# Two-layer network of mixers, feed-forward blocks, sparse attention, recurrence and routed experts

A Trainium2 kernel in Tile, and a series of changes to it. Each change is traced through the code, then its result is given.

The kernel keeps the 512 × 1024 activations transposed in one SBUF tile `xT` and runs the stages of `ALL` on it in turn. Most weights arrive by DMA in tiles of the shared three-buffer tag `raw`, where `rawtile` caches a 256-column slice for later readers, and `split` and `parts` turn operands into a high and a low float32r half that `mm3` multiplies in three matmuls. In `mixer` the eight tile pairs of `xs` feed the projections of four attention heads, a Fourier branch and a pooling branch, and the eight results in `ys` go through `w_out` back into `xT`. Matmuls write PSUM tags `mm`, `at`, `tr` and `ms` with 3, 3, 1 and 1 buffers, and the Scalar and Vector engines evacuate them. The framework derives waits from the tile accesses, and a tile returns its slot after its last accessor.

## The inputs

The reference program's inputs, by name, type and shape:

~~~text
x: float32 [1, 512, 1024]
ffn1_norm: float32 [2, 1024]
ffn1_w_gate: float32 [2, 1024, 2816]
ffn1_w_up: float32 [2, 1024, 2816]
ffn1_w_down: float32 [2, 2816, 1024]
mix_norm: float32 [2, 1024]
w_in: float32 [2, 1024, 2048]
pool_w: float32 [2, 4, 64, 64]
pool_scale: float32 [2, 256]
fourier_w: float32 [2, 256, 256]
lam_q1: float32 [2, 64]
lam_k1: float32 [2, 64]
lam_q2: float32 [2, 64]
lam_k2: float32 [2, 64]
attn_head_norm: float32 [2, 512]
w_out: float32 [2, 1024, 1024]
ffn2_norm: float32 [2, 1024]
ffn2_w_gate: float32 [2, 1024, 2816]
ffn2_w_up: float32 [2, 1024, 2816]
ffn2_w_down: float32 [2, 2816, 1024]
final_norm: float32 [1024]
c_2: float32 [1, 1024]
ada_w_2: float32 [2, 2, 1024, 3072]
ada_b_2: float32 [2, 2, 3072]
norm_g_2: float32 [2, 2, 1024]
rel_bias_2: float32 [32, 16]
nsa_w_in_2: float32 [1, 1024, 2608]
nsa_q_gain_2: float32 [1, 64]
nsa_k_gain_2: float32 [1, 3, 64]
nsa_cmp_pe_2: float32 [1, 2, 32, 64]
nsa_cmp_w1_2: float32 [1, 2, 2048, 64]
nsa_cmp_w2_2: float32 [1, 2, 64, 64]
nsa_w_out_2: float32 [1, 1024, 1024]
hgrn_w_in_2: float32 [1, 1024, 4096]
hgrn_lower_bounds_2: float32 [2, 1024]
hgrn_out_gain_2: float32 [1, 128]
hgrn_w_out_2: float32 [1, 1024, 1024]
moe_router_group_2: float32 [2, 1024, 4]
moe_router_expert_2: float32 [2, 1024, 16]
moe_w1_2: float32 [2, 16, 1024, 512]
moe_w3_2: float32 [2, 16, 1024, 512]
moe_w2_2: float32 [2, 16, 512, 1024]
~~~

## The kernel

This version passes the check below. Parts that the changes do not touch are left out, as marked.

~~~python
import math
from contextlib import ExitStack
import numpy as np
import concourse.bass as bass
import concourse.tile as tile
from concourse import mybir
from concourse.masks import make_identity
F32 = mybir.dt.float32
F32R = mybir.dt.float32r
I32 = mybir.dt.int32
AF = mybir.ActivationFunctionType
OP = mybir.AluOpType
AX = mybir.AxisListType
PSUM = bass.MemoryType.PSUM
P = 128
T = 512
D = 1024
KD = D // P
FF = 2816
EPS = 1e-6
DEPTH = 2
NB2 = 24
MRAW = 7
def constants():
# ... lines 25 to 35 left out
    for g, w in enumerate((2, 4, 8, 16)):
        left = w // 2
        right = w - 1 - left
        cnt = np.minimum(n + right + 1, T) - np.maximum(n - left, 0)
        inv[g // 2, 64 * (g % 2):64 * (g % 2) + 64] = (1.0 / cnt)[None]
    y = np.arange(7 * P)
    dist = -np.abs(np.arange(P)[:, None] - (y[None, :] - 3 * P))
    z = np.arange(5 * P)
    d = z - (P - 1)
# ... lines 45 to 52 left out
    for b in (16, 8, 4, 2, 1):
        sm.append((i32[:, None] // (2 * b) == i32[None] // (2 * b)) & (i32[:, None] % (2 * b) < b) & (i32[None] % (2 * b) >= b))
    sm.append(i32[:, None] == i32[None])
    scan = np.ones((P, T))
    scan[:, ::P] = 0.0
    t = np.arange(P)
    tok = t[:, None] + P * np.arange(4)[None]
    out = {
        "k_tri": t[:, None] < t[None],
        "k_e128": np.tile(P * np.arange(32), (P, 1)),
        "k_tok": np.concatenate([tok, tok + T], 1) - 2047,
        "k_iota": np.tile(n, (P, 1)),
        "k_lvl": np.tile(np.stack(sm, 1), (4, 1, 1)),
# ... lines 66 to 68 left out
        "k_dft64": ccs,
        "k_inv": inv,
        "k_dist": dist,
    }
    return {k: np.ascontiguousarray(v, dtype=np.float32) for k, v in out.items()}
class Net:
    def __init__(self, tc, ctx, a):
        self.tc, self.nc, self.a = tc, tc.nc, a
        self.ctx = ctx
        self.sb = ctx.enter_context(tc.tile_pool(name="sb", bufs=1))
        self.ps = ctx.enter_context(tc.tile_pool(name="ps", bufs=1, space=PSUM))
        self.dram = ctx.enter_context(tc.tile_pool(name="dram", bufs=1, space=bass.MemoryType.DRAM))
        self.n = 0
        self.raw = {}
        self.routers, self.mods, self.yd, self.ahead = {}, {}, [], False
    def t(self, tag, shape=(P, T), dt=F32, bufs=1, pool=None):
        self.n += 1
        return (pool or self.sb).tile(list(shape), dt, tag=tag, name=f"{tag}_{self.n}", bufs=bufs)
    def p(self, tag, shape=(P, T)):
        self.n += 1
        bufs = {"mm": 3, "at": 3, "tr": 1, "ms": 1}[tag]
        return self.ps.tile(list(shape), F32, tag=tag, name=f"{tag}_{self.n}", bufs=bufs)
    def setup(self, x):
        nc, a = self.nc, self.a
        self.rows = []
        for i in range(4):
            if i % 2 == 0:
                r2 = self.t("raw", (P, 2048), bufs=3)
            self.rows.append(r2[:, (i % 2) * D:(i % 2) * D + D])
            nc.sync.dma_start(self.rows[i], x[i * P:i * P + P, :])
        self.ident = self.t("ident", (P, P))
        make_identity(nc, self.ident)
        self.ones = self.t("ones", (P, P))
        nc.vector.memset(self.ones, 1.0)
        self.omean = self.t("omean", (P, 1))
        nc.vector.memset(self.omean, 1.0 / D)
        self.ohead = self.t("ohead", (P, 1))
        nc.vector.memset(self.ohead, 1.0 / P)
        self.ohalf = self.t("ohalf", (P, 2))
        nc.vector.memset(self.ohalf, 0.0)
        for g in range(2):
            nc.vector.memset(self.ohalf[64 * g:64 * g + 64, g:g + 1], 1.0 / 64)
        self.seg = self.t("seg", (P, 16))
        nc.vector.memset(self.seg, 1.0)
        nc.vector.memset(self.seg[:, ::4], 0.0)
        self.omean64 = self.t("omean64", (64, 64))
        nc.vector.memset(self.omean64, 1.0 / 64)
        self.col_at, self.stacks = {}, []
        self.put_layers("ffn1_norm")
        self.flush()
    def setup_rest(self):
        a, put = self.a, self.put
        for name in ("mix_norm", "ffn2_norm", "pool_scale", "attn_head_norm"):
            self.put_layers(name)
        put("final_norm", a["final_norm"])
        put("norm_g", a["norm_g_2"].rearrange("l s d -> (l s d)"))
        self.flush()
        put("c", a["c_2"].rearrange("b d -> (b d)"))
        put("ada_b", a["ada_b_2"].rearrange("l s d -> (l s d)"))
        put("out_gain", a["hgrn_out_gain_2"][0])
        put("bounds", a["hgrn_lower_bounds_2"].rearrange("l d -> (l d)"))
        self.flush()
        put("pe", a["nsa_cmp_pe_2"][0].rearrange("s i d -> (s i d)"))
        for name, ap in (("q_gain", a["nsa_q_gain_2"][0]), ("ks_gain", a["nsa_k_gain_2"][0, 1]),
                         ("kw_gain", a["nsa_k_gain_2"][0, 2]), ("kc_gain", a["nsa_k_gain_2"][0, 0])):
            put(name, ap, twice=True)
        self.flush()
    def put_layers(self, name):
        ap = self.a[name]
        self.put(name, ap.rearrange("l d -> (l d)"))
        i, at = self.col_at[name]
        for l in range(DEPTH):
            self.col_at[name, l] = i, at + l * ap.shape[1] // P
    def put(self, name, ap, twice=False):
        nc = self.nc
        if not self.stacks or self.stacks[-1][2]:
            t = self.t("rows", (P, P), bufs=2)
            nc.vector.memset(t, 0.0)
            self.stacks.append([t, 0, False])
        t, at, _ = self.stacks[-1]
        if twice:
            n = 1
            for g in range(2):
                nc.sync.dma_start(t[at:at + 1, 64 * g:64 * g + 64], ap.rearrange("(k p) -> k p", k=1))
        else:
            n = ap.shape[0] // P
            nc.sync.dma_start(t[at:at + n, :], ap.rearrange("(k p) -> k p", p=P))
        self.col_at[name] = (len(self.stacks) - 1, at)
        self.stacks[-1][1] += n
    def flush(self):
        nc = self.nc
        t, n, _ = self.stacks[-1]
        pt = self.p("ms")
        nc.tensor.transpose(pt[:, :P], t, self.ident)
        c = self.t(f"cols{len(self.stacks)}", (P, n))
        nc.vector.tensor_copy(c, pt[:, :n])
        self.stacks[-1][2] = c
    def col(self, name, k=0, n=1):
        i, at = self.col_at[name]
        return self.stacks[i][2][:, at + k:at + k + n]
    def rawtile(self, key, ap, kt, cols):
        if key not in self.raw:
            t = self.t("raw", (P, 2048), bufs=3)
            v = t[:, :kt * cols].rearrange("p (k n) -> p k n", k=kt)
            self.nc.sync.dma_start(v, ap.rearrange("(k p) n -> p k n", p=P))
            self.raw[key] = v
        return self.raw[key]
    def split(self, src, kt, cols):
        nc = self.nc
        hi = self.t("hi", (P, 1024), F32R, bufs=3)[:, :kt * cols].rearrange("p (k n) -> p k n", k=kt)
        lo = self.t("lo", (P, 1024), F32R, bufs=3)[:, :kt * cols].rearrange("p (k n) -> p k n", k=kt)
        nc.scalar.activation(hi, src, AF.Copy)
        nc.vector.tensor_tensor(lo, src, hi, op=OP.subtract)
        return hi, lo
    def wcols(self, name, w, c0, k0=0, kt=KD):
        u = c0 // 256 * 256
        n = min(256, w.shape[1] - u)
        r = self.rawtile((name, u, k0), w[k0 * P:(k0 + kt) * P, u:u + n], kt, n)
        m = min(P, w.shape[1] - c0)
        return self.split(r[:, :, c0 - u:c0 - u + m], kt, m)
    def mm3(self, out, lhs, rhs, first=True, last=True):
        nc = self.nc
        n = len(lhs)
        for k in range(n):
            (lh, ll), (rh, rl) = lhs[k], rhs[k]
            nc.tensor.matmul(out, lh, rh, start=first and k == 0, stop=False)
            nc.tensor.matmul(out, lh, rl, start=False, stop=False)
            nc.tensor.matmul(out, ll, rh, start=False, stop=last and k == n - 1)
    def lin_t(self, out, w, xs, first=True, last=True):
        hi, lo = w
        n = hi.shape[1]
        self.mm3(out, [(hi[:, k, :], lo[:, k, :]) for k in range(n)], xs, first, last)
    def stack(self, f, tag, bufs, pool, scale=None):
        nc = self.nc
        d = self.t("dup", (P, 544), bufs=2)[:, :T]
        for j in range(2):
            nc.sync.dma_start(d[64 * j:64 * j + 64, :], f)
        q = self.t(tag, dt=F32R, bufs=bufs, pool=pool)
        nc.scalar.activation(q, d, AF.Copy)
        nc.gpsimd.tensor_tensor(q[64:, :], d[64:, :], q[64:, :], op=OP.subtract)
        return q
    def double(self, fs, tag, bufs, pool):
        nc = self.nc
        n = sum(f.shape[1] for f in fs)
        d = self.t("dup", (P, 544), bufs=2)[:, :n]
        at = 0
# ... lines 215 to 224 left out
    def score(self, out, q, ks, c, last=True):
        for x in range(2):
            self.nc.tensor.matmul(out, q, ks[x][:, c], start=x == 0, stop=last and x == 1)
    def rsqrt(self, out, src, tag, shape):
        nc = self.nc
        v = self.t(tag + "v", shape, bufs=2)
        h = self.t(tag + "h", shape, bufs=2)
        nc.vector.tensor_scalar(v, src, EPS, None, op0=OP.add)
        nc.vector.tensor_scalar(h.bitcast(I32), v.bitcast(I32), 1, None, op0=OP.arith_shift_right)
        nc.vector.tensor_scalar(out.bitcast(I32), h.bitcast(I32), -1, 0x5F3759DF, op0=OP.mult, op1=OP.add)
        for _ in range(3):
            nc.vector.tensor_tensor(h, out, out, op=OP.mult)
            nc.vector.scalar_tensor_tensor(h, h, -0.5, v, op0=OP.mult, op1=OP.mult)
            nc.vector.scalar_tensor_tensor(out, h, 1.5, out, op0=OP.add, op1=OP.mult)
    def rms_col(self, acc, weight):
        nc = self.nc
        pv = self.p("ms")
        for i in range(4):
            nc.tensor.matmul(pv[:, i:i + 1], acc[:, i * P:i * P + P], weight, start=True, stop=True)
        y = self.t("rcol", (P, 4), bufs=3)
        self.rsqrt(y, pv[:, :4], "rs", (P, 4))
        return y
    def rms_row(self, y, copy=True):
        nc = self.nc
        dg = self.t("tmp", bufs=6)
        for i in range(4):
            nc.vector.tensor_scalar(dg[:, i * P:i * P + P], self.ident, y[:, i:i + 1], None, op0=OP.mult)
        pb = self.p("ms")
        nc.tensor.matmul(pb, self.ones, dg, start=True, stop=True)
        if not copy:
            return pb
        rb = self.t("rb", bufs=2)
        nc.vector.tensor_copy(rb, pb)
        return rb
    def rms(self, acc, weight):
        y = self.rms_col(acc, weight)
        return self.rms_row(y), y
    def parts(self, src, scale, tag, bufs):
        nc = self.nc
        hi = self.t(tag + "h", src.shape, F32R, bufs=bufs)
        lo = self.t(tag + "l", src.shape, F32R, bufs=bufs)
        if scale is None:
            nc.scalar.activation(hi, src, AF.Copy)
            nc.vector.tensor_tensor(lo, src, hi, op=OP.subtract)
        else:
            nc.scalar.activation(hi, src, AF.Copy, scale=scale)
            nc.vector.scalar_tensor_tensor(lo, src, scale, hi, op0=OP.mult, op1=OP.subtract)
        return hi, lo
    def sumsq(self):
        return self.sumsqs((None,))[0]
    def sumsqs(self, gains):
        nc = self.nc
        accs = [None] * len(gains)
        for k in range(KD):
            for j, gain in enumerate(gains):
                s = self.t("tmp", bufs=6)
                nc.scalar.activation(s, self.xT[:, k, :], AF.Square, scale=1.0 if gain is None else self.col(gain, k))
                if accs[j] is None:
                    accs[j] = s
                else:
                    m = self.t("tmp", bufs=6)
                    nc.vector.tensor_tensor(m, accs[j], s, op=OP.add)
                    accs[j] = m
        return accs
    def enter(self, gain):
        xs = [self.parts(self.xT[:, k, :], self.col(gain, k), "x", 8) for k in range(KD)]
        rb, rc = self.rms(self.sumsq(), self.omean)
        return xs, rb, rc
    def turn_x(self):
        nc = self.nc
        self.xT = self.t("xT", (P, KD, T))
        for i, r in enumerate(self.rows):
            for h in range(2):
                pt = self.p("mm")
                for k in range(4):
                    c = (4 * h + k) * P
                    nc.tensor.transpose(pt[:, k * P:k * P + P], r[:, c:c + P], self.ident)
                o, pt = self.xT[:, 4 * h:4 * h + 4, i * P:i * P + P], pt.rearrange("p (k t) -> p k t", k=4)
                if h:
                    nc.scalar.activation(o, pt, AF.Copy)
                else:
                    nc.vector.tensor_copy(o, pt)
    def store_x(self, out):
        nc = self.nc
        for i in range(4):
            r = self.t("raw", (P, 2048), bufs=3)[:, :D]
            for h in range(2):
                pt = self.p("mm")
                for k in range(4):
                    nc.tensor.transpose(pt[:, k * P:k * P + P], self.xT[:, 4 * h + k, i * P:i * P + P], self.ident)
                nc.vector.tensor_copy(r[:, h * T:h * T + T], pt)
            nc.sync.dma_start(out[i * P:i * P + P, :], r)
    def ffn(self, l, name, mod=None):
        nc, a = self.nc, self.a
        wg, wu, wd = (a[f"{name}_w_{s}"][l] for s in ("gate", "up", "down"))
        with self.tc.tile_pool(name=f"{name}{l}", bufs=1) as pool:
            bg = iter(())
            if mod is not None:
                bg = self.modulation(*mod, pool)
            xs, rb, _ = self.enter((f"{name}_norm", l))
            for c0, c1 in ((0, 6), (6, 12), (12, 18), (18, 22)):
                acts = []
                for f in range(c0, c1):
                    pg = self.p("mm")
                    self.lin_t(pg, self.wcols((name, l, "g"), wg, f * P), xs)
                    pu = self.p("mm")
                    self.lin_t(pu, self.wcols((name, l, "u"), wu, f * P), xs)
                    g = self.t("g", bufs=2, pool=pool)
                    nc.vector.tensor_tensor(g, pg, rb, op=OP.mult)
                    s = self.t("s", bufs=2, pool=pool)
                    nc.scalar.activation(s, g, AF.Silu)
                    u = self.t("u", bufs=2, pool=pool)
                    nc.vector.tensor_tensor(u, pu, rb, op=OP.mult)
                    nc.vector.tensor_tensor(u, s, u, op=OP.mult)
                    hi = self.t("ah", dt=F32R, bufs=8, pool=pool)
                    lo = self.t("al", dt=F32R, bufs=8, pool=pool)
                    nc.scalar.activation(hi, u, AF.Copy)
                    nc.vector.tensor_tensor(lo, u, hi, op=OP.subtract)
                    acts.append((hi, lo))
                    if "c" not in self.col_at:
                        self.setup_rest()
                    next(bg, None)
                for d in range(KD):
                    next(bg, None)
                    pd = self.p("mm")
                    self.lin_t(pd, self.wcols((name, l, "d"), wd, d * P, c0, c1 - c0), acts)
                    nc.vector.scalar_tensor_tensor(self.xT[:, d, :], pd, 0.5, self.xT[:, d, :],
                                                   op0=OP.mult, op1=OP.add)
            for _ in bg:
                pass
    def lam(self, l, lam_init):
        nc, a = self.nc, self.a
        v = self.t("tmp", bufs=6)[:, :256].rearrange("p (i d) -> p i d", i=4)
        for i, s in enumerate(("lam_q1", "lam_k1", "lam_q2", "lam_k2")):
            src = a[s][l]
            nc.sync.dma_start(v[:, i, :], bass.AP(src.tensor, src.offset, [[0, P], [1, 64]]))
# ... lines 361 to 367 left out
        nc.vector.tensor_tensor(n, e[:, 1:2], e[:, 0:1], op=OP.subtract)
        nc.vector.tensor_scalar(n, n, -lam_init, None, op0=OP.add)
        return n
    def mixer(self, l):
        nc, a = self.nc, self.a
        w = a["w_in"][l]
        lam_init = 0.8 - 0.6 * math.exp(-0.3 * l)
        with self.tc.tile_pool(name=f"mix{l}", bufs=1) as pool:
            xs, rb, rc = self.enter(("mix_norm", l))
            nlam = self.lam(l, lam_init)
            dist = self.t("dist", (P, 7 * P), dt=F32R, pool=pool)
            dr = self.t("raw", (P, 2048), bufs=3)[:, :7 * P]
            nc.sync.dma_start(dr, a["k_dist"])
            nc.scalar.activation(dist, dr, AF.Copy)
            ys = [None] * 8
            v = self.t("v", (P, 4, T), pool=pool)
            heads = []
            for h in range(4):
                qk = []
                for s, c0, sc in (("q", 512, 0.125), ("k", 1024, 1.0)):
                    pt = self.p("mm")
                    self.lin_t(pt, self.wcols(("w_in", l), w, c0 + h * P), xs)
                    f = self.t("tmp", bufs=6)
                    nc.vector.scalar_tensor_tensor(f, pt, sc, rb, op0=OP.mult, op1=OP.mult)
                    for j in range(2):
                        r = slice(64 * j, 64 * j + 64)
                        if s == "q":
                            qk.append(self.stack(f[r], "qs", 4, pool))
                        else:
                            qk.append(self.double([f[r]], "kd", 4, pool))
                heads.append(qk)
                if h == 1:
                    for c in range(2):
                        self.mix_tok(("v", l, c), w, 1536 + 256 * c, xs, rc, v[:, :, 256 * c:256 * c + 256])
                if h == 2:
                    self.pool_mix(l, w, xs, rb, pool, ys)
                if h >= 1:
                    self.diff_head(l, h - 1, heads[h - 1], dist, nlam, pool, v, ys, lam_init)
            f = self.t("f", (P, 4, 256), pool=pool)
            self.mix_tok(("f", l), w, 256, xs, rc, f)
            ys[:2] = [self.parts(y, None, "x", 8) for y in ys[:2]]
            self.diff_head(l, 3, heads[3], dist, nlam, pool, v, ys, lam_init)
            self.fourier(l, f, pool, ys)
            wo = a["w_out"][l]
            for d in range(KD):
                pd = self.p("mm")
                self.lin_t(pd, self.wcols(("w_out", l), wo, d * P), ys)
                nc.vector.tensor_tensor(self.xT[:, d, :], pd, self.xT[:, d, :], op=OP.add)
    def mix_tok(self, key, w, c0, xs, rc, out, scale=1.0):
        nc = self.nc
        n = 256
        r = self.rawtile(key, w[:, c0:c0 + n], KD, n)
        wp = []
        for k in range(0, KD, 4):
            hi, lo = self.split(r[:, k:k + 4, :], 4, n)
            wp += [(hi[:, j, :], lo[:, j, :]) for j in range(4)]
        for i in range(4):
            pt = self.p("mm")
            lhs = [(h[:, i * P:i * P + P], o[:, i * P:i * P + P]) for h, o in xs]
            self.mm3(pt[:, :n], lhs, wp)
            nc.scalar.activation(out[:, i, :], pt[:, :n], AF.Copy, scale=scale if rc is None else rc[:, i:i + 1])
    def diff_head(self, l, h, qk, dist, nlam, pool, v, ys, lam_init):
        nc = self.nc
        slope = 2.0 ** (-8.0 * (h + 1) / 4)
        sid = self.t("sid", (P, P), dt=F32R, bufs=2, pool=pool)
        nc.scalar.activation(sid, self.ident, AF.Copy, scale=slope)
        at = self.t("attnT", (P, 4, T), bufs=1, pool=pool)
        for i in range(4):
            qs = slice(i * P, i * P + P)
            st = self.t("st", (P, 6), bufs=3, pool=pool)
            pr = []
            for j in range(2):
                s = self.p("at")
                self.score(s, qk[j][:, qs], qk[2 + j], slice(0, T), False)
                nc.tensor.matmul(s, sid, dist[:, (3 - i) * P:(3 - i) * P + T], start=False, stop=True)
                nc.vector.tensor_reduce(st[:, j:j + 1], s, axis=AX.X, op=OP.max, negate=True)
                e = self.t("e", bufs=4, pool=pool)
                nc.scalar.activation(e, s, AF.Exp, bias=st[:, j:j + 1], accum_out=st[:, 2 + j:3 + j])
                pr.append(e)
            nc.vector.reciprocal(st[:, 4:6], st[:, 2:4])
            nc.vector.tensor_tensor(st[:, 5:6], st[:, 5:6], nlam, op=OP.mult)
            nc.vector.tensor_scalar(pr[1], pr[1], st[:, 5:6], None, op0=OP.mult)
            nc.vector.scalar_tensor_tensor(pr[0], pr[0], st[:, 4:5], pr[1], op0=OP.mult, op1=OP.add)
            pt = self.p("tr")
            for k in range(4):
                nc.tensor.transpose(pt[:, k * P:k * P + P], pr[0][:, k * P:k * P + P], self.ident)
            nc.scalar.activation(at[:, :, qs], pt.rearrange("p (k t) -> p k t", k=4), AF.Copy)
        po = self.p("ms")
        for k in range(4):
            nc.tensor.matmul(po, v[:, k, h * P:h * P + P], at[:, k, :], start=k == 0, stop=k == 3)
        o = self.t("tmp", bufs=6)
        nc.scalar.activation(o, po, AF.Copy)
        sq = self.t("tmp", bufs=6)
        nc.scalar.activation(sq, o, AF.Square)
        rb = self.rms_row(self.rms_col(sq, self.ohead), False)
        g = self.t("hg", (P, 1), bufs=2, pool=pool)
        nc.vector.tensor_scalar(g, self.col(("attn_head_norm", l), h), 1.0 - lam_init, None, op0=OP.mult)
        nc.vector.scalar_tensor_tensor(o, o, g, rb, op0=OP.mult, op1=OP.mult)
        ys[4 + h] = self.parts(o, None, "x", 8)
    def fourier(self, l, f, pool, ys):
        nc, a = self.nc, self.a
        cs = self.t("ccs", (P, 2, P), pool=pool)
        nc.sync.dma_start(cs, a["k_dft64"].rearrange("s p n -> p s n"))
        fw = self.t("fw", (P, 2, 256), pool=pool)
        nc.sync.dma_start(fw, a["fourier_w"][l].rearrange("(k p) n -> p k n", p=P))
        tabs = []
        for s in range(2):
            r = self.t("raw", (P, 2048), bufs=3).rearrange("p (k n) -> p k n", k=4)
            nc.sync.dma_start(r, a["k_dft"][s].rearrange("(k p) n -> p k n", p=P))
            tabs.append(r)
        yt = []
        for c in range(2):
            py = self.p("ms")
            for s in range(2):
                pa = self.p("mm")
                for k in range(4):
                    nc.tensor.matmul(pa, f[:, k, c * P:c * P + P], tabs[s][:, k, :], start=k == 0, stop=k == 3)
                m = self.t("tmp", bufs=6)
                nc.scalar.activation(m, pa, AF.Copy)
                nc.tensor.matmul(py, cs[:, s, :], m, start=s == 0, stop=s == 1)
            y = self.t("tmp", bufs=6)
            nc.scalar.activation(y, py, AF.Copy)
            yt.append(y)
        for c in range(2):
            po = self.p("ms")
            for k in range(2):
                nc.tensor.matmul(po, fw[:, k, c * P:c * P + P], yt[k], start=k == 0, stop=k == 1)
            ys[2 + c] = self.parts(po, None, "x", 8)
    def pool_mix(self, l, w, xs, rb, pool, ys):
        nc, a = self.nc, self.a
        B = 8
        for c in range(2):
            bd = self.t("pw", (P, P), bufs=2, pool=pool)
            nc.vector.memset(bd, 0.0)
            for g in range(2):
                s = slice(64 * g, 64 * g + 64)
                nc.sync.dma_start(bd[s, s], a["pool_w"][l, 2 * c + g])
            inv = self.t("inv", bufs=2, pool=pool)
            nc.sync.dma_start(inv, a["k_inv"][c])
            pt = self.p("mm")
            self.lin_t(pt, self.wcols(("w_in", l), w, c * P), xs)
            av = self.t("pa", (P, T + 2 * B), bufs=1, pool=pool)
            b = self.t("pb", (P, T + 2 * B), bufs=1, pool=pool)
            d = self.t("pd", (P, T + 2 * B), bufs=1, pool=pool)
            nc.vector.memset(av, 0.0)
            nc.vector.memset(b, 0.0)
            nc.vector.memset(d, 0.0)
            nc.vector.tensor_tensor(av[:, B:B + T], pt, rb, op=OP.mult)
            def add(o, i, r, dl, dr, e):
                lo, n = B - e, T + 2 * e
                nc.vector.tensor_tensor(o[r, lo:lo + n], i[r, lo + dl:lo + dl + n], i[r, lo + dr:lo + dr + n], op=OP.add)
            al, up = slice(0, P), slice(64, P)
            add(b, av, al, -1, 0, 7)
            if c == 0:
                add(d, b, up, -1, 1, 0)
                res = ((b, slice(0, 64)), (d, up))
            else:
                add(d, b, al, -1, 1, 6)
                add(b, d, al, -2, 2, 4)
                add(d, b, up, -4, 4, 0)
                res = ((b, slice(0, 64)), (d, up))
            m = self.t("tmp", bufs=6)
            for src, r in res:
                nc.vector.tensor_tensor(m[r, :], src[r, B:B + T], inv[r, :], op=OP.mult)
            nc.vector.tensor_tensor(m, m, av[:, B:B + T], op=OP.subtract)
            po = self.p("ms")
            nc.tensor.matmul(po, bd, m, start=True, stop=True)
            o = self.t("po", bufs=2, pool=pool)
            nc.scalar.activation(o, po, AF.Copy, scale=self.col(("pool_scale", l), c))
            ys[c] = o
    def final(self):
        nc = self.nc
        rb, _ = self.rms(self.sumsq(), self.omean)
        for k in range(KD):
            nc.vector.scalar_tensor_tensor(self.xT[:, k, :], self.xT[:, k, :], self.col("final_norm", k), rb,
                                           op0=OP.mult, op1=OP.mult)
    def final_enter(self, l, s):
        nc = self.nc
        m = self.mods[l, s]
        g = self.t("fgain", (P, KD))
        nc.vector.tensor_tensor(g, m[:, 24:32], self.col("final_norm", 0, KD), op=OP.mult)
        pv = self.p("ms")
        for j, acc in enumerate(self.sumsqs((None, "final_norm"))):
            for i in range(4):
                nc.tensor.matmul(pv[:, 4 * j + i:4 * j + i + 1], acc[:, i * P:i * P + P], self.omean, start=True, stop=True)
# ... lines 553 to 560 left out
        ry = self.rms_row(y)
        xs = [self.modulate(k, g[:, k:k + 1], rz, m[:, k:k + 1]) for k in range(KD)]
        for k in range(KD):
            nc.vector.scalar_tensor_tensor(self.xT[:, k, :], self.xT[:, k, :], self.col("final_norm", k), ry,
                                           op0=OP.mult, op1=OP.mult)
        return xs
    def modulate(self, k, gain, rb, shift):
        nc = self.nc
        h = self.t("tmp", bufs=6)
        nc.vector.scalar_tensor_tensor(h, self.xT[:, k, :], gain, rb, op0=OP.mult, op1=OP.mult)
        hi = self.t("xh", (P, T), F32R, bufs=8)
        lo = self.t("xl", (P, T), F32R, bufs=8)
        nc.scalar.activation(hi, h, AF.Identity, bias=shift)
        nc.vector.scalar_tensor_tensor(lo, h, shift, hi, op0=OP.add, op1=OP.subtract)
        return hi, lo
    def modulation(self, l, s, pool):
        nc, a = self.nc, self.a
        if not hasattr(self, "cond"):
            self.cond = self.t("cond", (P, KD))
            nc.scalar.activation(self.cond, self.col("c", 0, KD), AF.Silu)
        w = a["ada_w_2"][l, s]
        m = self.t(f"mod{l}{s}", (P, 32))
# ... lines 583 to 602 left out
    def enter2(self, l, s, rb=None):
        m = self.mods[l, s]
        if rb is None:
            rb, _ = self.rms(self.sumsq(), self.omean)
        return [self.modulate(k, m[:, 24 + k:25 + k], rb, m[:, k:k + 1]) for k in range(KD)]
    def add_gated(self, name, wo, ys, m, l):
        nc = self.nc
        pl = self.p("tr") if l in self.routers else None
        for d in range(KD):
            pd = self.p("mm")
            self.lin_t(pd, self.wcols((name,), wo, d * P), ys)
            if d and pl is not None:
                self.logits(pl, l, d - 1)
            nc.vector.scalar_tensor_tensor(self.xT[:, d, :], pd, m[:, 16 + d:17 + d], self.xT[:, d, :],
                                           op0=OP.mult, op1=OP.add)
        return pl
    def logits(self, pl, l, k):
        for i in range(4):
            self.nc.tensor.matmul(pl[:, 20 * i:20 * i + 20], self.xT[:, k, i * P:i * P + P], self.routers[l][0][:, k, :],
                                  start=k == 0 and i == 0, stop=k == KD - 1 and i == 3)
    def bias_line(self):
# ... lines 624 to 634 left out
        self.line = self.dram.tile([16, 5 * P], F32, name="line_d")
        nc.sync.dma_start(self.line, line)
    def expand(self, y, pool):
        nc = self.nc
        rx = self.t("tmp", bufs=6).rearrange("p (i j d) -> p i j d", i=4, j=2)
        nc.vector.tensor_copy(rx, y.rearrange("p (i j) -> p i j", j=2).unsqueeze(3).to_broadcast([P, 4, 2, 64]))
        pt = self.p("tr")
        for i in range(4):
            nc.tensor.matmul(pt[:, i * P:i * P + P], rx[:, i].rearrange("p j d -> p (j d)"), self.ident,
                             start=True, stop=True)
        return pt
# ... lines 646 to 658 left out
    def nsa(self, xs):
# ... lines 660 to 664 left out
        with self.tc.tile_pool(name="nsa", bufs=1) as pool:
# ... lines 666 to 677 left out
            with self.tc.tile_pool(name="cmp", bufs=1) as cpool:
# ... lines 679 to 709 left out
            with self.tc.tile_pool(name="att", bufs=1) as apool:
# ... lines 711 to 719 left out
        return self.add_gated("nsa_out", a["nsa_w_out_2"][0], ys, m, 0)
    def compress(self, w, xs, pool, cpool):
        nc, a = self.nc, self.a
        out = []
# ... lines 724 to 773 left out
        return out
    def nsa_pair(self, t, q, ks, kw, vs, vw, vc, gates, qpool, pool, ys):
        nc = self.nc
        g = t // 2
# ... lines 778 to 860 left out
    def hgrn_ahead(self):
        w = self.a["hgrn_w_in_2"][0]
        self.rawtile((("hgrn_in",), 1024, 0), w[:, 1024:1280], KD, 256)
        self.rawtile((("hgrn_in",), 0, 0), w[:, 0:256], KD, 256)
        self.rawtile(("hgrn", "v", 0), w[:, 2048:2304], KD, 256)
        self.ahead = self.wcols(("hgrn_in",), w, 1024), self.wcols(("hgrn_in",), w, 0)
    def hgrn(self, rb=None):
# ... lines 868 to 872 left out
        with self.tc.tile_pool(name="hgrn", bufs=1) as pool:
# ... lines 874 to 892 left out
            def proj(c0, first=None):
                pt = self.p("mm")
                self.lin_t(pt, first or self.wcols(key, w, c0), xs)
                th = self.t("tmp", bufs=6)
                nc.scalar.activation(th, pt, AF.Tanh, scale=0.5)
                return pt, th
# ... lines 899 to 935 left out
        def mask(i, pg):
            nc.vector.copy_predicated(ad, lvl[:, i:i + 1, :].to_broadcast([P, 4, 32]).bitcast(I32),
                                      pg[:, :P].rearrange("p (c t) -> p c t", c=4))
        def small(pg, lhs, rhs):
            for x in range(16):
                r = slice(32 * x, 32 * x + 32)
                nc.tensor.matmul(pg[32 * (x % 4):32 * (x % 4) + 32, 32 * (x // 4):32 * (x // 4) + 32],
                                 lhs[:, r], rhs[:, r], start=True, stop=True)
# ... lines 944 to 954 left out
            def half(t, j):
                return t.rearrange("p (n h b) -> p n h b", h=2, b=b)[:, :, j, :]
# ... lines 957 to 1031 left out
    def fill(self, pool):
        nc = self.nc
        self.yd = [self.dram.tile([2 * T, D], F32, name=f"yd{l}") for l in range(DEPTH)]
        z = self.t("zero", (P, D), pool=pool)
        nc.gpsimd.memset(z, 0.0)
        for y in self.yd:
            for i in range(8):
                nc.sync.dma_start(y[i * P:(i + 1) * P, :], z)
# ... lines 1040 to 1055 left out
    def first_max(self, x, m, pool, out):
        v = self.nc.vector
        e, c = (self.t(n, (P, 4, 4), bufs=2, pool=pool) for n in ("fme", "fmc"))
        v.tensor_tensor(e, x, m.unsqueeze(2).to_broadcast([P, 4, 4]), op=OP.is_equal)
        v.tensor_tensor_scan(c.rearrange("p i e -> p (i e)"), self.seg, e.rearrange("p i e -> p (i e)"), 0.0,
                             op0=OP.mult, op1=OP.add)
        v.scalar_tensor_tensor(out, c, 1.0, e, op0=OP.is_equal, op1=OP.mult)
    def route(self, lg, pool):
        nc, a = self.nc, self.a
        v = nc.vector
        def t(name, *shape):
            return self.t(name, (P,) + shape, bufs=1, pool=pool)
        e128, iota = t("e128", 32), t("iota", T)
# ... lines 1069 to 1181 left out
    def moe(self, l, pl):
# ... lines 1183 to 1186 left out
        with self.tc.tile_pool(name=f"moe{l}", bufs=1) as pool:
# ... lines 1188 to 1204 left out
            hd = self.dram.tile([T, D], F32, name=f"hd{l}")
# ... lines 1206 to 1248 left out
    def more(self, j, oi, ti, tf, ws, iota, xe, hd, w, m, pool):
        nc = self.nc
        ci = self.t("oci", (P, 1), I32, pool=pool)
        nc.vector.tensor_copy(ci, ti[:, bass.ds(j + 16, 1)])
        cf = self.t("ocf", (P, 2), pool=pool)
        nc.vector.tensor_copy(cf[:, 0:1], tf[:, bass.ds(j + 16, 1)])
        nc.vector.tensor_copy(cf[:, 1:2], ws[:, bass.ds(j + 16, 1)])
        ec = self.t("oe", (1, 1), I32, pool=pool)
        nc.vector.tensor_copy(ec, oi[0:1, bass.ds(j, 1)])
        e = nc.values_load(ec[0:1, 0:1], engines=[mybir.EngineType.SP], min_val=0, max_val=15)
        ye = self.expert(xe, ci, cf[:, 1:2], hd, [x[bass.ds(e, 1)].rearrange("e k n -> (e k) n") for x in w], pool, True)
        self.add_rows(ye, cf[:, 0:1], iota, m)
# ... lines 1261 to 1273 left out
    def mraw(self, pool):
        x = self.turn
        self.turn += 1
        return self.t("raw", (P, 2048), bufs=3) if x % (3 + MRAW) < 3 and not self.ahead else self.t("mraw", (P, 2048), bufs=MRAW, pool=pool)
    def mpiece(self, w, k0, c0, pool):
        t = self.mraw(pool).rearrange("p (k n) -> p k n", k=4)
        self.nc.sync.dma_start(t, w[k0 * P:(k0 + 4) * P, c0:c0 + T].rearrange("(k p) n -> p k n", p=P))
        return t
    def mparts(self, w, k0, c0, pool):
        nc = self.nc
        r = self.mpiece(w, k0, c0, pool)
        out = []
        if not self.ahead:
            hi, lo = (self.t(n, (P, 1024), F32R, bufs=3).rearrange("p (k n) -> p k n", k=2) for n in ("hi", "lo"))
            nc.scalar.activation(hi, r[:, :2, :], AF.Copy)
            nc.vector.tensor_tensor(lo, r[:, :2, :], hi, op=OP.subtract)
            out = [(hi[:, z, :], lo[:, z, :]) for z in range(2)]
        return out + [self.parts(r[:, z, :], None, "x", 8) for z in range(len(out), 4)]
    def expert(self, xe, tcol, scale, hd, ws, pool, parts=False):
        nc = self.nc
        w1, w3, w2 = ws
        nc.gpsimd.indirect_dma_start(out=xe, out_offset=None, in_=hd,
                                     in_offset=bass.IndirectOffsetOnAxis(ap=tcol, axis=0),
                                     bounds_check=T - 1, oob_is_err=False)
        xp = []
# ... lines 1299 to 1309 left out
        for w in (w1, w3):
            po = self.p("mm")
            for k0 in (0, 4):
                wp = self.mparts(w, k0, 0, pool)
                self.mm3(po, xp[k0:k0 + 4], wp, k0 == 0, k0 == 4)
            ph.append(po)
        s = self.t("tmp", bufs=6)
        nc.scalar.activation(s, ph[0], AF.Silu)
# ... lines 1318 to 1324 left out
        nc.vector.tensor_tensor(lo, pt, hi, op=OP.subtract)
        ap = [(hi[:, k * P:k * P + P], lo[:, k * P:k * P + P]) for k in range(4)]
        ye = self.t("ye", (P, D), bufs=2, pool=pool) if not parts else [self.t(n, (P, 1024), F32R, bufs=3) for n in ("hi", "lo")]
        for c in range(2):
            po = self.p("mm")
            self.mm3(po, ap, self.mparts(w2, 0, c * T, pool))
            if not parts:
                nc.scalar.activation(ye[:, c * T:c * T + T], po, AF.Copy, scale=scale)
            else:
                cs = slice(c * T, c * T + T)
                nc.scalar.activation(ye[0][:, cs], po, AF.Copy, scale=scale)
                nc.vector.scalar_tensor_tensor(ye[1][:, cs], po, scale, ye[0][:, cs], op0=OP.mult, op1=OP.subtract)
        return ye
ALL = ("ffn1_0", "mix_0", "ffn2_0", "ffn1_1", "mix_1", "ffn2_1", "final", "nsa_0", "moe_0", "hgrn_1", "moe_1")
def body(ctx, tc, a, out, stages=ALL):
    net = Net(tc, ctx, a)
    net.setup(a["x"])
    net.turn_x()
    if stages[0] != "ffn1_0":
        net.setup_rest()
    need = [(int(s[-1]), 1 if s.startswith("moe") else 0) for s in stages if s[:3] in ("nsa", "moe", "hgr")]
    ffns = [s for s in stages if s.startswith("ffn")]
    if len(ffns) < len(need):
        with tc.tile_pool(name="mod", bufs=1) as pool:
            for n in need:
                for _ in net.modulation(*n, pool):
                    pass
        need = []
    rb = None
    for s in stages:
        l = int(s[-1]) if s[-1].isdigit() else 0
        if s == "final":
            if "nsa_0" not in stages:
                net.final()
        elif s.startswith("mix"):
            net.mixer(l)
        elif s.startswith("ffn"):
            if s == "ffn2_1" and "nsa_0" in stages:
                net.bias_line()
            net.ffn(l, s[:4], need.pop(0) if need else None)
        elif s.startswith("nsa"):
            if "ffn2_1" not in stages:
                net.bias_line()
            pl = net.nsa(net.final_enter(0, 0) if "final" in stages else net.enter2(0, 0))
        elif s.startswith("hgrn"):
            pl = net.hgrn(rb)
        else:
            if l not in net.routers:
                net.router(l)
                pl = net.p("tr")
                for k in range(KD - 1):
                    net.logits(pl, l, k)
            if not net.yd:
                with tc.tile_pool(name="zero", bufs=1) as pool:
                    net.fill(pool)
            rb = net.moe(l, pl)
    net.store_x(out)
def kernel(**inputs):
    import concourse.bacc as bacc
# ... lines 1384 to 1389 left out
    for k, v in given.items():
        arrays[f"in_{k}_dram"] = v
        aps[k] = nc.dram_tensor(f"in_{k}_dram", v.shape, mybir.dt.from_np(v.dtype), kind="ExternalInput").ap()
    out = nc.dram_tensor("out_0_dram", (T, D), F32, kind="ExternalOutput").ap()
# ... lines 1394 to 1398 left out
~~~

## The check

Each version is built for the chip and then run in the instruction-level simulator with its race detector on. The run must end, and the outputs must be finite and agree with the reference within bounds. A version can fail by a data race (a PSUM bank conflict among them), a semaphore race, a deadlock, NaN or inf, wrong values, a read of memory that it has not written, or a refusal by the build. The simulator fills memory that was never written with NaN and refuses most reads of bytes that still belong to an earlier tile. Tile gives a tile its slot at its first write; tiles of one tag take their slots in the order in which the code first writes them, while other ready work may be reordered; a deadlock over slots is found when the kernel is built.

## Change 1, to the kernel above

~~~diff
--- before.py
+++ after.py
@@ -88,14 +88,8 @@
         self.n += 1
         bufs = {"mm": 3, "at": 3, "tr": 1, "ms": 1}[tag]
         return self.ps.tile(list(shape), F32, tag=tag, name=f"{tag}_{self.n}", bufs=bufs)
-    def setup(self, x):
+    def setup(self):
         nc, a = self.nc, self.a
-        self.rows = []
-        for i in range(4):
-            if i % 2 == 0:
-                r2 = self.t("raw", (P, 2048), bufs=3)
-            self.rows.append(r2[:, (i % 2) * D:(i % 2) * D + D])
-            nc.sync.dma_start(self.rows[i], x[i * P:i * P + P, :])
         self.ident = self.t("ident", (P, P))
         make_identity(nc, self.ident)
         self.ones = self.t("ones", (P, P))
@@ -114,12 +108,12 @@
         self.omean64 = self.t("omean64", (64, 64))
         nc.vector.memset(self.omean64, 1.0 / 64)
         self.col_at, self.stacks = {}, []
-        self.put_layers("ffn1_norm")
-        self.flush()
-    def setup_rest(self):
-        a, put = self.a, self.put
-        for name in ("mix_norm", "ffn2_norm", "pool_scale", "attn_head_norm"):
-            self.put_layers(name)
+        put = self.put
+        for l in range(DEPTH):
+            for name in ("ffn1_norm", "mix_norm", "ffn2_norm"):
+                put((name, l), a[name][l])
+            put(("pool_scale", l), a["pool_scale"][l])
+            put(("attn_head_norm", l), a["attn_head_norm"][l])
         put("final_norm", a["final_norm"])
         put("norm_g", a["norm_g_2"].rearrange("l s d -> (l s d)"))
         self.flush()
@@ -157,11 +151,11 @@
         self.stacks[-1][1] += n
     def flush(self):
         nc = self.nc
-        t, n, _ = self.stacks[-1]
+        t = self.stacks[-1][0]
         pt = self.p("ms")
         nc.tensor.transpose(pt[:, :P], t, self.ident)
-        c = self.t(f"cols{len(self.stacks)}", (P, n))
-        nc.vector.tensor_copy(c, pt[:, :n])
+        c = self.t(f"cols{len(self.stacks)}", (P, P))
+        nc.vector.tensor_copy(c, pt[:, :P])
         self.stacks[-1][2] = c
     def col(self, name, k=0, n=1):
         i, at = self.col_at[name]
@@ -290,20 +284,19 @@
         xs = [self.parts(self.xT[:, k, :], self.col(gain, k), "x", 8) for k in range(KD)]
         rb, rc = self.rms(self.sumsq(), self.omean)
         return xs, rb, rc
-    def turn_x(self):
+    def load_x(self, x):
         nc = self.nc
         self.xT = self.t("xT", (P, KD, T))
-        for i, r in enumerate(self.rows):
+        for i in range(4):
+            r = self.t("raw", (P, 2048), bufs=3)[:, :D]
+            nc.sync.dma_start(r, x[i * P:i * P + P, :])
             for h in range(2):
                 pt = self.p("mm")
                 for k in range(4):
                     c = (4 * h + k) * P
                     nc.tensor.transpose(pt[:, k * P:k * P + P], r[:, c:c + P], self.ident)
-                o, pt = self.xT[:, 4 * h:4 * h + 4, i * P:i * P + P], pt.rearrange("p (k t) -> p k t", k=4)
-                if h:
-                    nc.scalar.activation(o, pt, AF.Copy)
-                else:
-                    nc.vector.tensor_copy(o, pt)
+                nc.vector.tensor_copy(self.xT[:, 4 * h:4 * h + 4, i * P:i * P + P],
+                                      pt.rearrange("p (k t) -> p k t", k=4))
     def store_x(self, out):
         nc = self.nc
         for i in range(4):
@@ -341,8 +334,6 @@
                     nc.scalar.activation(hi, u, AF.Copy)
                     nc.vector.tensor_tensor(lo, u, hi, op=OP.subtract)
                     acts.append((hi, lo))
-                    if "c" not in self.col_at:
-                        self.setup_rest()
                     next(bg, None)
                 for d in range(KD):
                     next(bg, None)
@@ -1338,10 +1329,8 @@
 ALL = ("ffn1_0", "mix_0", "ffn2_0", "ffn1_1", "mix_1", "ffn2_1", "final", "nsa_0", "moe_0", "hgrn_1", "moe_1")
 def body(ctx, tc, a, out, stages=ALL):
     net = Net(tc, ctx, a)
-    net.setup(a["x"])
-    net.turn_x()
-    if stages[0] != "ffn1_0":
-        net.setup_rest()
+    net.setup()
+    net.load_x(a["x"])
     need = [(int(s[-1]), 1 if s.startswith("moe") else 0) for s in stages if s[:3] in ("nsa", "moe", "hgr")]
     ffns = [s for s in stages if s.startswith("ffn")]
     if len(ffns) < len(need):
~~~

The change loads all parameter columns in `setup`, removes `setup_rest`, copies full-width column tiles in `flush`, and replaces `turn_x` with `load_x`. Two things are to be checked: whether each stack stays within 128 rows with every name that `col` reads recorded at its own rows, and whether four successive `x` tiles can pass through the three `raw` slots in `load_x`.

`put` records `(len(self.stacks) - 1, at)` and advances by `ap.shape[0] // P`, or by 1 with `twice`. The first stack takes per layer three norms of 8 rows, 2 rows of `pool_scale` and 4 of `attn_head_norm`: 60 for two layers. `final_norm` adds 8 and `norm_g` 2 × 2 × 8 = 32, so 100 of 128 rows are used. The keys `("ffn1_norm", l)`, `("mix_norm", l)`, `("pool_scale", l)` and the like are the ones that `enter`, `pool_mix` and `diff_head` hand to `col`; the later stacks keep their puts. Each stack is memset to 0.0 before its loads, so the 128-column copy in `flush` reads only written values.

In `load_x` one DMA writes the 1024 columns of `r`, and eight transposes read exactly these. The fourth tile waits for the transposes of the first. Those need `self.ident`, written in `setup`, and `mm` slots, which each `tensor_copy` into `xT` frees. None of them needs a later `raw` tile, so the slots turn over, and 4 × 8 blocks fill `xT`.

Verdict: it passes the check.

Result: the version passed the check.

## Change 2, on top of change 1

~~~diff
--- before.py
+++ after.py
@@ -390,15 +390,13 @@
                 if h == 1:
                     for c in range(2):
                         self.mix_tok(("v", l, c), w, 1536 + 256 * c, xs, rc, v[:, :, 256 * c:256 * c + 256])
-                if h == 2:
-                    self.pool_mix(l, w, xs, rb, pool, ys)
                 if h >= 1:
                     self.diff_head(l, h - 1, heads[h - 1], dist, nlam, pool, v, ys, lam_init)
+            self.diff_head(l, 3, heads[3], dist, nlam, pool, v, ys, lam_init)
             f = self.t("f", (P, 4, 256), pool=pool)
             self.mix_tok(("f", l), w, 256, xs, rc, f)
-            ys[:2] = [self.parts(y, None, "x", 8) for y in ys[:2]]
-            self.diff_head(l, 3, heads[3], dist, nlam, pool, v, ys, lam_init)
             self.fourier(l, f, pool, ys)
+            self.pool_mix(l, w, xs, rb, pool, ys)
             wo = a["w_out"][l]
             for d in range(KD):
                 pd = self.p("mm")
@@ -493,7 +491,7 @@
             for g in range(2):
                 s = slice(64 * g, 64 * g + 64)
                 nc.sync.dma_start(bd[s, s], a["pool_w"][l, 2 * c + g])
-            inv = self.t("inv", bufs=2, pool=pool)
+            inv = self.t("raw", (P, 2048), bufs=3)[:, :T]
             nc.sync.dma_start(inv, a["k_inv"][c])
             pt = self.p("mm")
             self.lin_t(pt, self.wcols(("w_in", l), w, c * P), xs)
@@ -523,9 +521,7 @@
             nc.vector.tensor_tensor(m, m, av[:, B:B + T], op=OP.subtract)
             po = self.p("ms")
             nc.tensor.matmul(po, bd, m, start=True, stop=True)
-            o = self.t("po", bufs=2, pool=pool)
-            nc.scalar.activation(o, po, AF.Copy, scale=self.col(("pool_scale", l), c))
-            ys[c] = o
+            ys[c] = self.parts(po, self.col(("pool_scale", l), c), "x", 8)
     def final(self):
         nc = self.nc
         rb, _ = self.rms(self.sumsq(), self.omean)
~~~

The change moves `pool_mix` after `fourier`, loads `inv` through `raw`, and splits its result directly with `parts`. Two things are to be checked: whether `pool_mix` can finish reading `xs` while earlier `parts` calls wait for `xh` and `xl` slots and hold `tmp` and `ms` tiles, and whether the `raw` order of `tabs`, `inv` and the cached `w_in` slice lets each get a slot.

`xs` holds all 8 slots of `xh` and of `xl` until `lin_t` at `c == 1` has read it. Meanwhile four `diff_head` results `o` and the two `y` of `fourier` fill the 6 slots of `tmp`, and the first `po` of `fourier` keeps the one `ms` slot. So `m` of `pool_mix` waits. Besides `xs`, the `lin_t` at `c == 1` needs only `hi`, `lo`, the cached slice and an `mm` slot, none of which depends on `m`. Once it ends, `xs` frees its slots, the waiting `parts` run in order, and 4 + 2 + 2 results fit the 8 slots.

The `raw` order is two `tabs`, `inv`, the slice, `inv`. The tables are last read by the matmuls of the second pass in `fourier`; with four `o` and one `y` held, each `m` there passes through the sixth `tmp` slot. Their two slots then go to the slice and the second `inv`, while the first `inv` keeps the third. The slice stays in place for `c == 1`, and every tile obtains a slot.

Verdict: it passes the check.

Result: the version passed the check.

## Change 3, on top of change 1

~~~diff
--- before.py
+++ after.py
@@ -127,12 +127,6 @@
                          ("kw_gain", a["nsa_k_gain_2"][0, 2]), ("kc_gain", a["nsa_k_gain_2"][0, 0])):
             put(name, ap, twice=True)
         self.flush()
-    def put_layers(self, name):
-        ap = self.a[name]
-        self.put(name, ap.rearrange("l d -> (l d)"))
-        i, at = self.col_at[name]
-        for l in range(DEPTH):
-            self.col_at[name, l] = i, at + l * ap.shape[1] // P
     def put(self, name, ap, twice=False):
         nc = self.nc
         if not self.stacks or self.stacks[-1][2]:
@@ -493,7 +487,7 @@
             for g in range(2):
                 s = slice(64 * g, 64 * g + 64)
                 nc.sync.dma_start(bd[s, s], a["pool_w"][l, 2 * c + g])
-            inv = self.t("inv", bufs=2, pool=pool)
+            inv = self.t("raw", (P, 2048), bufs=3)[:, :T]
             nc.sync.dma_start(inv, a["k_inv"][c])
             pt = self.p("mm")
             self.lin_t(pt, self.wcols(("w_in", l), w, c * P), xs)
~~~

The change deletes the method `put_layers` and loads `inv` in `pool_mix` from the shared three-buffer `raw` tag, leaving the call at `h == 2`. Two things are to be checked: whether the `raw` slices that `wcols` caches at head 2 can stay in their slots until head 3 reads them, and whether no remaining code calls `put_layers` or needs the `col_at` entries it made.

For head 2 `c0 + h * P` is 768 for q and 1280 for k, and for head 3 it is 896 and 1408, which round down to the same `u`. Both cached slices therefore stay until head 3's `split` has read them, and two of three `raw` slots are taken when `pool_mix` starts. Its first `raw` write is `inv`, its second the `w_in` slice with `u` of 0.

The slice finds no slot. `inv` leaves only after `m` is formed from `src`, which comes from `av`, from `pt`, and so from the slice. Head 3 cannot release its pair early: its `hi` and `lo` tiles are first written after those of `pool_mix`, which read the slice. Each of the three holders thus waits for the slice, and the slice waits for one of them.

As to `put_layers`, `setup` of the version it starts from calls `put` with keys `(name, l)` itself, and no printed line of that version calls the method, so deleting it changes nothing. The slot circle is a deadlock.

Verdict: it deadlocks.

Result: the version deadlocked.

~~~text
DeadlockException: Deadlock detected!
Tile pa_652_3548 (needed by I-3551, InstMemset from kernel.py::497) is waiting for a slot of tag 'pa' of pool 'mix0' (bufs=1); all of that tag's slots are held by pa_641_3496.
Tile pb_653_3549 (needed by I-3552, InstMemset from kernel.py::498) is waiting for a slot of tag 'pb' of pool 'mix0' (bufs=1); all of that tag's slots are held by pb_642_3497.
Tile pd_654_3550 (needed by I-3553, InstMemset from kernel.py::499) is waiting for a slot of tag 'pd' of pool 'mix0' (bufs=1); all of that tag's slots are held by pd_643_3498.
Tile raw_638_3466 (needed by I-3467, InstDMACopy from kernel.py::161) is waiting for a slot of tag 'raw' of pool 'sb' (bufs=3); all of that tag's slots are held by raw_616_3368, raw_625_3413, raw_636_3463.
[cut]
~~~

## Change 4, on top of change 2

~~~diff
--- before.py
+++ after.py
@@ -127,12 +127,6 @@
                          ("kw_gain", a["nsa_k_gain_2"][0, 2]), ("kc_gain", a["nsa_k_gain_2"][0, 0])):
             put(name, ap, twice=True)
         self.flush()
-    def put_layers(self, name):
-        ap = self.a[name]
-        self.put(name, ap.rearrange("l d -> (l d)"))
-        i, at = self.col_at[name]
-        for l in range(DEPTH):
-            self.col_at[name, l] = i, at + l * ap.shape[1] // P
     def put(self, name, ap, twice=False):
         nc = self.nc
         if not self.stacks or self.stacks[-1][2]:
@@ -390,13 +384,14 @@
                 if h == 1:
                     for c in range(2):
                         self.mix_tok(("v", l, c), w, 1536 + 256 * c, xs, rc, v[:, :, 256 * c:256 * c + 256])
+                if h == 2:
+                    self.pool_mix(l, w, xs, rb, pool, ys)
                 if h >= 1:
                     self.diff_head(l, h - 1, heads[h - 1], dist, nlam, pool, v, ys, lam_init)
             self.diff_head(l, 3, heads[3], dist, nlam, pool, v, ys, lam_init)
             f = self.t("f", (P, 4, 256), pool=pool)
             self.mix_tok(("f", l), w, 256, xs, rc, f)
             self.fourier(l, f, pool, ys)
-            self.pool_mix(l, w, xs, rb, pool, ys)
             wo = a["w_out"][l]
             for d in range(KD):
                 pd = self.p("mm")
~~~

The change deletes `put_layers` and moves `pool_mix` back to `h == 2`, keeping `inv` in `raw` and the direct `parts` call on `po`. Two things are to be checked: whether `po` can release the single `ms` slot while `xs` still has later readers, and whether the `raw` slices cached for heads 2 and 3 can keep their slots through the loads of `pool_mix`.

`parts` reads `po` from the single `ms` slot and writes `xh` and `xl`, whose 8 slots each belong to `xs`. Still to read `xs` are `lin_t` at `c == 1`, two `lin_t` calls of head 3 and `mix_tok` for `f`. They use `raw`, `hi`, `lo` and `mm` tiles and no `ms` tile; even with head 3's two `pt` held, the third `mm` slot serves the four `pt` of `mix_tok` in turn. The wait of `po` closes no circle.

The `raw` slices of head 2, with `u` 768 and 1280, are read again at head 3, so they hold two of three slots when `pool_mix` runs. `inv` takes the last one, and the `w_in` slice must wait. `inv` is released after `m`, which needs `av` from `pt`, the product of that slice. Head 3's `split` would release the others, but its `hi` and `lo` follow those of `pool_mix` in their tags, and `pool_mix` cannot write them without the slice. No holder can finish, which is a deadlock.

Verdict: it deadlocks.

Result: the version deadlocked.

~~~text
DeadlockException: Deadlock detected!
Tile pa_653_3550 (needed by I-3553, InstMemset from kernel.py::496) is waiting for a slot of tag 'pa' of pool 'mix0' (bufs=1); all of that tag's slots are held by pa_641_3496.
Tile pb_654_3551 (needed by I-3554, InstMemset from kernel.py::497) is waiting for a slot of tag 'pb' of pool 'mix0' (bufs=1); all of that tag's slots are held by pb_642_3497.
Tile pd_655_3552 (needed by I-3555, InstMemset from kernel.py::498) is waiting for a slot of tag 'pd' of pool 'mix0' (bufs=1); all of that tag's slots are held by pd_643_3498.
Tile raw_638_3466 (needed by I-3467, InstDMACopy from kernel.py::161) is waiting for a slot of tag 'raw' of pool 'sb' (bufs=3); all of that tag's slots are held by raw_616_3368, raw_625_3413, raw_636_3463.
[cut]
~~~
